# A change to a kernel

A Trainium2 kernel in Tile for eight cores. Each change is traced through the code before it is run; then its result is given, and at the end why.

## The inputs

From the reference program:

~~~python
D_MODEL = 4096
BATCH = 1
SEQ = 256
DEPTH = 1
MLA_HEADS = 16
Q_LORA_RANK = 1024
KV_LORA_RANK = 512
QK_NOPE_DIM = 128
QK_ROPE_DIM = 64
QK_HEAD_DIM = QK_NOPE_DIM + QK_ROPE_DIM
V_HEAD_DIM = 128
MLA_WIDTH = MLA_HEADS * V_HEAD_DIM
ROPE_THETA = 10000.0
Q_BLOCK = 128
DIL_GROUPS = ((128, 1), (512, 4), (2048, 16))
N_DIL_GROUPS = 3
DSWA_HEADS_PER_GROUP = 8
DSWA_HEADS = N_DIL_GROUPS * DSWA_HEADS_PER_GROUP
DSWA_HEAD_DIM = 128
DSWA_QKV_WIDTH = DSWA_HEADS * DSWA_HEAD_DIM
DSWA_WIDTH = DSWA_HEADS_PER_GROUP * DSWA_HEAD_DIM
REL_BUCKETS = 32
REL_MAX_DISTANCE = 1024
DEEPNORM_ALPHA = (2.0 * DEPTH) ** 0.25
DEEPNORM_BETA = (8.0 * DEPTH) ** -0.25
LN_EPS = 1e-5
RMS_EPS = 1e-6
NEG_INF = -1e30
IN_SPLITS = (
    Q_LORA_RANK,
    KV_LORA_RANK + QK_ROPE_DIM,
    DSWA_QKV_WIDTH,
    DSWA_QKV_WIDTH,
    DSWA_QKV_WIDTH,
    MLA_WIDTH,
    DSWA_WIDTH,
    D_MODEL,
    D_MODEL,
)
IN_WIDTH = sum(IN_SPLITS)
DSWA_V_START = IN_OFFSETS[3]
~~~

The reference program's inputs, by name, type and shape, before any split over the cores:

~~~text
x: bfloat16 [1, 256, 4096]
emb_ln_g: bfloat16 [4096]
emb_ln_b: bfloat16 [4096]
rel_bias: bfloat16 [32, 24]
w_in: bfloat16 [1, 4096, 22080]
q_a_norm_g: bfloat16 [1, 1024]
w_q_b: bfloat16 [1, 1024, 3072]
kv_a_norm_g: bfloat16 [1, 512]
w_kv_b: bfloat16 [1, 512, 4096]
w_o_mla: bfloat16 [1, 2048, 4096]
w_o_dswa: bfloat16 [1, 1024, 4096]
w_out: bfloat16 [1, 4096, 4096]
ln_g: bfloat16 [1, 4096]
ln_b: bfloat16 [1, 4096]
~~~

## The kernel

This version passes the check below.

~~~python
import math
import numpy as np
import ml_dtypes
from concourse import mybir, bass
BF = mybir.dt.bfloat16
F32 = mybir.dt.float32
ACT = mybir.ActivationFunctionType
ALU = mybir.AluOpType
AX = mybir.AxisListType
EN = mybir.EngineType
CORES = ("core_a", "core_b", "hbm")
GROUP = [list(range(8))]
ALPHA = 2.0 ** 0.25
S, D = 256, 4096
O_KV, O_DQ, O_DK, O_DV = 1024, 1600, 4672, 7744
O_GM, O_GD, O_RM, O_RD = 10816, 12864, 13888, 17984
def input_shard_spec():
    return {
        "x": (None, None, CORES),
        "emb_ln_g": (CORES,),
        "emb_ln_b": (CORES,),
        "w_q_b": (None, None, CORES),
        "w_kv_b": (None, None, CORES),
        "w_o_mla": (None, None, CORES),
        "w_o_dswa": (None, None, CORES),
        "w_out": (None, None, CORES),
        "rel_bias": (None, CORES),
        "ln_g": (None, CORES),
        "ln_b": (None, CORES),
    }
def _bias_select():
    rel = np.arange(-255, 256)
    n = np.abs(rel)
    nf = np.maximum(n, 1).astype(np.float32)
    large = 8 + (np.log(nf / np.float32(8)) / np.float32(math.log(1024 / 8)) * np.float32(8)).astype(np.int32)
    large = np.minimum(large, 15)
    bucket = np.where(rel > 0, 16, 0) + np.where(n < 8, n, large)
    m = np.zeros((35, 511), np.float32)
    m[bucket, np.arange(511)] = 1.0
    for g, (w, dil) in enumerate(((128, 1), (512, 4), (2048, 16))):
        half = w // (2 * dil)
        ok = (n % dil == 0) & (n // dil <= half)
        m[32 + g] = ~ok
    return m.astype(ml_dtypes.bfloat16)
def _group_select():
    m = np.zeros((3, 24), np.float32)
    for h in range(24):
        m[h // 8, h] = -1e30
    return m.astype(ml_dtypes.bfloat16)
def _rope_table():
    pos = np.arange(S, dtype=np.float32)
    inv = (1.0 / (np.float32(10000.0) ** (np.arange(0, 64, 2, dtype=np.float32) / np.float32(64)))).astype(np.float32)
    ang = (pos[:, None] * inv[None, :]).astype(np.float32)
    c, s = np.cos(ang).T, np.sin(ang).T
    cos = np.concatenate([c, c, c, c], 0)
    sin = np.concatenate([s, -s, s, -s], 0)
    return np.stack([cos, sin], 1).astype(np.float32)
def kernel(tc, ins, outs):
    nc = tc.nc
    pid = nc.partition_id()
    v, sc, te, gp, sy = nc.vector, nc.scalar, nc.tensor, nc.gpsimd, nc.sync
    out = outs[0][0]
    x = ins["x"][0]
    win = ins["w_in"][0]
    c_sel = nc.inline_tensor(_bias_select(), "bias_select")
    c_grp = nc.inline_tensor(_group_select(), "group_select")
    c_rope = nc.inline_tensor(_rope_table(), "rope_table")
    eye = np.eye(128, dtype=np.float32)
    c_id = nc.inline_tensor(np.concatenate([eye, eye[::-1]], 1).astype(ml_dtypes.bfloat16), "ident_flip")
    toe = nc.dram_tensor("toeplitz", [3, 511], BF)
    with tc.sbuf_pool(name="lay", bufs=1) as lay, \
            tc.sbuf_pool(name="one", bufs=1) as one, \
            tc.sbuf_pool(name="wp", bufs=7) as wp, \
            tc.sbuf_pool(name="tmp", bufs=2) as tmp, \
            tc.psum_pool(name="acc", bufs=4) as accp, \
            tc.psum_pool(name="att", bufs=2) as attp, \
            tc.psum_pool(name="tp", bufs=2) as tpp, \
            tc.manual_schedule(engines={EN.PE, EN.SP, EN.Activation, EN.DVE}):
        def T(shape, dt, name):
            return one.tile(shape, dt, name=name)
        def L(shape, dt, name, offset):
            return lay.tile(shape, dt, name=name, offset=offset)
        streams = iter(range(99))
        def gather(dst, src):
            with tc.collective(replica_groups=GROUP, shared_outs=[dst], sems=1, stream="s%d" % next(streams)) as cc:
                (r,) = cc.sems
                inc = cc.remote_dma_broadcast_einops(dst, src, remote_sem=r, repeat="R p f -> S p R f")
                cc.wait_inc(r, inc, acquire=[dst])
        def after(inst, other):
            tc.add_manual_dep(inst.ins, other.ins.name,
                              mybir.DependencyInfo(mybir.DependencyClass.Sync, mybir.DependencyReason.DATA),
                              reason="bandwidth")
        xo = L([128, 2, 512], BF, "xo", 66336)
        rows = T([8, 128], BF, "rows")
        rows2 = T([12, 128], BF, "rows2")
        ident_flip = T([128, 256], BF, "ident_flip")
        ident, flip = ident_flip[:, 0:128], ident_flip[:, 128:256]
        sy.dma_start(out=xo[:, 0, :], in_=x[0:128, :])
        sc.dma_start(out=xo[:, 1, :], in_=x[128:256, :])
        sc.dma_start(out=ident_flip[:], in_=c_id[:, :])
        sc.dma_start(out=rows[0:4, :], in_=ins["emb_ln_g"][:].rearrange("(a b) -> a b", b=128))
        sc.dma_start(out=rows[4:8, :], in_=ins["emb_ln_b"][:].rearrange("(a b) -> a b", b=128))
        wqk = L([128, 4, 1600], BF, "wqk", 0)
        for k in range(4):
            sy.dma_start(out=wqk[:, k, :], in_=win[bass.ds(pid * 512 + k * 128, 128), 0:1600])
        gp.dma_start(out=rows2[0:8, :], in_=ins["q_a_norm_g"][0].rearrange("(a b) -> a b", b=128))
        gp.dma_start(out=rows2[8:12, :], in_=ins["kv_a_norm_g"][0].rearrange("(a b) -> a b", b=128))
        sel = T([35, 511], BF, "sel")
        gp.dma_start(out=sel[:], in_=c_sel[:, :])
        hsel = T([35, 3], BF, "hsel")
        gp.dma_start(out=hsel[0:32, :], in_=ins["rel_bias"][:, :])
        gp.dma_start(out=hsel[32:35, :], in_=c_grp[:, bass.ds(pid * 3, 3)])
        def load_w(src, off, width, ks, kc, gates=()):
            res = []
            for i, k in enumerate(range(0, ks, kc)):
                t = wp.tile([128, kc, width], BF, name="w", tag="w")
                cols = src[k * 128:(k + kc) * 128, :] if off is None else src[k * 128:(k + kc) * 128, bass.ds(off, width)]
                d = sy.dma_start(out=t[:], in_=cols.rearrange("(k p) n -> p k n", p=128))
                for at, g in gates:
                    if at == i:
                        after(d, g)
                res.append(t)
            return lambda k: res[k // kc][:, k % kc, :]
        warm = T([128, 512], BF, "warm")
        v.memset(warm[:], 0.0)
        wact = T([128, 1], F32, "wact")
        sc.activation(wact[:], warm[:, 0:1], ACT.Exp)
        def warm_up(n):
            a = accp.tile([128, 512], F32, name="a", tag="acc")
            for _ in range(n):
                te.matmul(a[:], warm[:, 0:128], warm[:], start=True, stop=True)
        warm_up(9)
        stp = T([128, 2, 6], F32, "stp")
        for t in range(2):
            bn = v.bn_stats(stp[:, t, :], xo[:, t, :])
        stev = T([128, 8, 2, 6], F32, "stev")
        gather(stev[:].rearrange("p r t f -> p r (t f)"), stp[:].rearrange("p t f -> p (t f)"))
        nhalf = T([128, 2], F32, "nhalf")
        gp.memset(nhalf[:], -0.5)
        onesf = T([128, 128], F32, "onesf")
        gp.memset(onesf[:], 1.0)
        onesb = T([128, 1], BF, "onesb")
        gp.memset(onesb[:], 1.0)
        rs = L([128, 8, 442], F32, "rs", 12800)
        gp.memset(rs[:, :, 384:416], 0.0)
        gwb = T([128, 13, 2], F32, "gwb")
        gp.memset(gwb[:, 12, :], 0.0)
        gcol = T([128, 21], F32, "gcol")
        gp.memset(gcol[:, 20:21], 1.0)
        identf = T([128, 128], F32, "identf")
        gp.tensor_copy(identf[:], ident)
        prow = tpp.tile([128, 8], BF, name="prow", tag="tp")
        te.transpose(prow[:], rows[:], ident[0:8, 0:8])
        v.tensor_copy(gcol[:, 0:8], prow[:])
        xg = L([128, 2, 4, 258], BF, "xg", 62208)
        xg_ready = None
        gp.memset(xg[:, 1, :, 256:258], 0.0)
        for i in range(2):
            px = tpp.tile([128, 2, S], BF, name="px", tag="tp")
            for k in range(2):
                for t in range(2):
                    te.transpose(px[:, k, t * 128:(t + 1) * 128], xo[:, t, (2 * i + k) * 128:(2 * i + k + 1) * 128], ident)
            for k in range(2):
                sc.activation(xg[:, 0, 2 * i + k, 0:256], px[:, k, :], ACT.Copy, scale=gcol[:, 2 * i + k:2 * i + k + 1])
            for k in range(2):
                g = v.scalar_tensor_tensor(xg[:, 1, 2 * i + k, 0:256], px[:, k, :], gcol[:, 2 * i + k:2 * i + k + 1],
                                           xg[:, 0, 2 * i + k, 0:256], op0=ALU.mult, op1=ALU.subtract)
                xg_ready = xg_ready or g
        v.tensor_copy(xg[:, 0, :, 256], gcol[:, 0:4])
        v.tensor_copy(xg[:, 0, :, 257], gcol[:, 4:8])
        def bias_rows():
            pv = tpp.tile([3, 511], F32, name="pv", tag="tp")
            te.matmul(pv[:], hsel[:], sel[:], start=True, stop=True)
            vb = T([3, 511], BF, "vb")
            sc.copy(vb[:], pv[:])
            sc.dma_start(out=toe[:, :], in_=vb[:])
            prow = tpp.tile([128, 12], BF, name="prow", tag="tp")
            te.transpose(prow[:], rows2[:], ident[0:12, 0:12])
            v.tensor_copy(gcol[:, 8:20], prow[:])
        def qa_tiles(ms, hooks={}):
            accs = {m: accp.tile([128, 258], F32, name="a", tag="acc") for m in ms}
            for k in range(4):
                for m in ms:
                    mw = 128 if m < 12 else 64
                    for hl in range(2):
                        te.matmul(accs[m][0:mw, :], wqk[:, k, m * 128:m * 128 + mw], xg[:, hl, k, :],
                                  start=k == 0 and hl == 0, stop=k == 3 and hl == 1)
                if k in hooks:
                    hooks[k]()
            return accs
        def qa_evict(accs):
            for m, a in accs.items():
                mw = 128 if m < 12 else 64
                src = a[0:mw, 0:256].rearrange("p (s t) -> p s t", s=8)
                if m % 2 == 0:
                    d = v.tensor_copy(rs[0:mw, :, m * 32:(m + 1) * 32], src)
                    v.tensor_copy(gwb[0:mw, m, :], a[0:mw, 256:258])
                else:
                    sc.copy(rs[0:mw, :, m * 32:(m + 1) * 32], src)
                    sc.copy(gwb[0:mw, m, :], a[0:mw, 256:258])
            return d
        mv = T([128, 2, 2], F32, "mv")
        stc = T([128, 2, 8, 6], F32, "stc")
        rstd = T([128, 2], F32, "rstd")
        nmr = T([128, 2], F32, "nmr")
        hown = T([128, 2, 512], F32, "hown")
        hto = L([128, 4, S], BF, "hto", 70432)
        def h_transposed():
            v.tensor_copy(stc[:], stev[:].rearrange("p r t f -> p t r f"))
            for t in range(2):
                v.bn_aggr(mv[:, t, :], stc[:, t, :, :])
            v.tensor_scalar(rstd[:], mv[:, :, 1], 1e-5, None, op0=ALU.add)
            gp.tensor_tensor(rstd[:], rstd[:], nhalf[:], op=ALU.pow)
            v.scalar_tensor_tensor(nmr[:], mv[:, :, 0], -1.0, rstd[:], op0=ALU.mult, op1=ALU.mult)
            sc.activation(hown[:, 0, :], xo[:, 0, :], ACT.Identity, bias=nmr[:, 0:1], scale=rstd[:, 0:1])
            v.tensor_scalar(hown[:, 1, :], xo[:, 1, :], mv[:, 1, 0:1], rstd[:, 1:2], op0=ALU.subtract, op1=ALU.mult)
            for t in range(2):
                ph = tpp.tile([128, 4, 128], F32, name="ph", tag="tp")
                for k in range(4):
                    te.transpose(ph[:, k, :], hown[:, t, k * 128:(k + 1) * 128], identf[:])
                for k in range(4):
                    dst = hto[:, k, t * 128:(t + 1) * 128]
                    if t == 0:
                        v.tensor_scalar(dst, ph[:, k, :], gcol[:, k:k + 1], gcol[:, 4 + k:5 + k], op0=ALU.mult, op1=ALU.add)
                    else:
                        sc.activation(dst, ph[:, k, :], ACT.Identity, bias=gcol[:, 4 + k:5 + k], scale=gcol[:, k:k + 1])
        first = qa_tiles(range(4), {2: h_transposed})
        qa_evict(first)
        second = qa_tiles(range(4, 6))
        hT = L([128, 32, S], BF, "hT", 29056)
        gather(hT[:].rearrange("p (r k) f -> p r (k f)", k=4), hto[:].rearrange("p k f -> p (k f)"))
        bias_rows()
        last = qa_evict(second)
        w_dq = load_w(win, pid * 384 + O_DQ, 384, 32, 8, gates=((0, xg_ready), (2, last)))
        bias = T([128, 3, 2, S], BF, "bias")
        tap = toe[:, :]
        for t in range(2):
            src = bass.AP(tap.tensor, 128 - 128 * t, [[1, 128], [511, 3], [1, S]])
            sy.dma_start(out=bias[:, :, t, :], in_=src)
        rope = T([128, 2, S], F32, "rope")
        sy.dma_start(out=rope[:], in_=c_rope[:, :, :])
        w_dk = load_w(win, pid * 384 + O_DK, 384, 32, 8)
        qa_evict(qa_tiles(range(6, 8)))
        dgs = []
        for t in range(2):
            for col in (mv[:, t, 0:1], rstd[:, t:t + 1]):
                dgs.append(tmp.tile([128, 128], F32, name="dg", bufs=4))
                v.tensor_scalar(dgs[-1][:], ident, col, None, op0=ALU.mult)
        qa_evict(qa_tiles(range(8, 10)))
        pmr = attp.tile([128, 2, S], F32, name="pmr", tag="s")
        for t in range(2):
            for i in range(2):
                te.matmul(pmr[:, i, t * 128:(t + 1) * 128], onesf[:], dgs[2 * t + i][:], start=True, stop=True)
        qa_evict(qa_tiles(range(10, 12)))
        qa_evict(qa_tiles([12]))
        v.tensor_copy(rs[:, :, 416:442], gwb[:].rearrange("p m c -> p (m c)").unsqueeze(1).to_broadcast([128, 8, 26]))
        rcv = L([128, 8, 442], F32, "rcv", 45824)
        with tc.collective(replica_groups=GROUP, shared_outs=[rcv[:]], sems=1, stream="parts") as cc:
            (r,) = cc.sems
            inc = cc.remote_dma_broadcast_einops(rcv[:], rs[:], remote_sem=r, rearrange="R p S f -> S p R f")
            cc.wait_inc(r, inc, acquire=[rcv[:]])
        mr = T([128, 2, 32], F32, "mr")
        v.tensor_copy(mr[:], pmr[:, :, bass.ds(pid * 32, 32)])
        ropo = T([128, 2, 32], F32, "ropo")
        v.tensor_copy(ropo[:], rope[:, :, bass.ds(pid * 32, 32)])
        wqb = T([128, 8, 384], BF, "wqb")
        sy.dma_start(out=wqb[:], in_=ins["w_q_b"][0].rearrange("(k p) n -> p k n", p=128))
        wkvb = T([128, 4, 512], BF, "wkvb")
        sy.dma_start(out=wkvb[:], in_=ins["w_kv_b"][0].rearrange("(k p) n -> p k n", p=128))
        w_dv = load_w(win, pid * 384 + O_DV, 384, 32, 8)
        w_gm = load_w(win, pid * 256 + O_GM, 256, 32, 16)
        w_gd = load_w(win, pid * 128 + O_GD, 128, 32, 32)
        gbo = T([128, 2, 512], BF, "gbo")
        lngb = T([128, 2, 512], BF, "lngb")
        for i, (one_gb, last_gb) in enumerate((("emb_ln_g", "ln_g"), ("emb_ln_b", "ln_b"))):
            sy.dma_start(out=gbo[:, i, :], in_=ins[one_gb][:].partition_broadcast(128))
            sy.dma_start(out=lngb[:, i, :], in_=ins[last_gb][0].partition_broadcast(128))
        wom = L([128, 16, 512], BF, "wom", 0)
        sy.dma_start(out=wom[:], in_=ins["w_o_mla"][0].rearrange("(k p) n -> p k n", p=128))
        w_r = [[load_w(win, pid * 512 + O_RM, 256, 32, 16), load_w(win, pid * 512 + O_RD, 256, 32, 16)], None]
        def proj(w, cols, hooks={}):
            accs = [accp.tile([128, S], F32, name="a", tag="acc") for _ in cols]
            for c in range(4):
                for c0, a in zip(cols, accs):
                    for k in range(c * 8, c * 8 + 8):
                        te.matmul(a[:], w(k)[:, c0:c0 + 128], hT[:, k, :], start=k == 0, stop=k == 31)
                if c in hooks:
                    hooks[c]()
            return accs
        dqT = T([128, 3, S], BF, "dqT")
        dkT = T([128, 3, S], BF, "dkT")
        dvt = T([128, 2, 384], BF, "dvt")
        def tok(ap, n):
            return ap.unsqueeze(1).to_broadcast([128, n, 32])
        def feat(ap, n):
            return ap.unsqueeze(2).to_broadcast([128, n, 32])
        for j, a in enumerate(proj(w_dq, (0, 128, 256))):
            sc.activation(dqT[:, j, :], a[:], ACT.Copy, scale=128.0 ** -0.5)
        v.tensor_tensor(rcv[:, 0:4, :], rcv[:, 0:4, :], rcv[:, 4:8, :], op=ALU.add)
        v.tensor_tensor(rcv[:, 0:2, :], rcv[:, 0:2, :], rcv[:, 2:4, :], op=ALU.add)
        qk = T([128, 442], F32, "qk")
        v.tensor_tensor(qk[:], rcv[:, 0, :], rcv[:, 1, :], op=ALU.add)
        qk3 = qk[:, 0:416].rearrange("p (m t) -> p m t", t=32)
        gwr = qk[:, 416:442].rearrange("p (m c) -> p m c", c=2)
        u = T([128, 13, 32], F32, "u")
        v.tensor_tensor(u[:], tok(mr[:, 0, :], 13), feat(gwr[:, :, 0], 13), op=ALU.mult)
        v.tensor_tensor(u[:], qk3, u[:], op=ALU.subtract)
        v.tensor_tensor(u[:], u[:], tok(mr[:, 1, :], 13), op=ALU.mult)
        v.tensor_tensor(u[:], u[:], feat(gwr[:, :, 1], 13), op=ALU.add)
        sq = T([128, 12, 32], BF, "sq")
        sc.activation(sq[:], u[:, 0:12, :], ACT.Square)
        kt = T([64, 2, 32], F32, "kt")
        kpo = u[0:64, 12, :]
        v.tensor_tensor(kt[:, 0, :], kpo, ropo[0:64, 0, :], op=ALU.mult)
        v.tensor_tensor(kt[0:32, 1, :], u[32:64, 12, :], ropo[32:64, 1, :], op=ALU.mult)
        v.tensor_tensor(kt[32:64, 1, :], u[0:32, 12, :], ropo[0:32, 1, :], op=ALU.mult)
        v.tensor_tensor(u[0:64, 12, :], kt[:, 0, :], kt[:, 1, :], op=ALU.add)
        v.tensor_copy(u[64:128, 12, :], u[0:64, 12, :])
        v.tensor_tensor(u[:, 0:12, :], u[:, 0:12, :], feat(gcol[:, 8:20], 12), op=ALU.mult)
        rr = T([32, 2], F32, "rr")
        dr = T([32, 2, 32], F32, "dr")
        def sums():
            pss = tpp.tile([32, 2], F32, name="pss", tag="tp")
            for m in range(12):
                i = 0 if m < 8 else 1
                te.matmul(pss[:, i:i + 1], sq[:, m, :], onesb[:], start=m in (0, 8), stop=m in (7, 11))
            v.tensor_scalar(rr[:, 0:1], pss[:, 0:1], 1.0 / 1024, 1e-6, op0=ALU.mult, op1=ALU.add)
            v.tensor_scalar(rr[:, 1:2], pss[:, 1:2], 1.0 / 512, 1e-6, op0=ALU.mult, op1=ALU.add)
            gp.tensor_tensor(rr[:], rr[:], nhalf[0:32, :], op=ALU.pow)
            for i in range(2):
                v.tensor_scalar(dr[:, i, :], ident[0:32, 0:32], rr[:, i:i + 1], None, op0=ALU.mult)
        apk = T([128, 2, 13, 32], BF, "apk")
        aev = L([128, 8, 2, 13, 32], BF, "aev", 45824)
        def normed():
            pr = tpp.tile([128, 2, 32], F32, name="pr", tag="tp")
            te.matmul(pr[:], onesf[0:32, :], dr[:], start=True, stop=True)
            v.tensor_tensor(u[:, 0:8, :], u[:, 0:8, :], tok(pr[:, 0, :], 8), op=ALU.mult)
            v.tensor_tensor(u[:, 8:12, :], u[:, 8:12, :], tok(pr[:, 1, :], 4), op=ALU.mult)
            v.tensor_copy(apk[:, 0, :, :], u[:])
            v.tensor_tensor(apk[:, 1, :, :], u[:], apk[:, 0, :, :], op=ALU.subtract)
            gather(aev[:].rearrange("p r h m t -> p r (h m t)"), apk[:].rearrange("p h m t -> p (h m t)"))
        for j, a in enumerate(proj(w_dk, (0, 128, 256), {1: sums, 2: normed})):
            sc.copy(dkT[:, j, :], a[:])
        wpe = L([128, 8, 2, 64], BF, "wpe", 70432)
        sc.copy(wpe[:], wqb[:].rearrange("p k (h n) -> p k h n", h=2)[:, :, :, 128:192])
        opf = T([128, 3, 2, 66], F32, "opf")
        opk = opf[:].bitcast(BF)
        mds, ps, pts = {}, {}, {}
        def dil_s(j):
            s = attp.tile([128, 2, S], F32, name="s", tag="s")
            for t in range(2):
                te.matmul(s[:, t, :], dqT[:, j, t * 128:(t + 1) * 128], dkT[:, j, :], start=True, stop=False)
                te.matmul(s[:, t, :], flip, bias[:, j, t, :], start=False, stop=True)
            md = tmp.tile([128, 2, 2], F32, name="md", bufs=3)
            nm = tmp.tile([128, 2], F32, name="nm")
            v.reduce_max(md[:, :, 0], s[:], axis=AX.X)
            v.tensor_scalar(nm[:], md[:, :, 0], -1.0, None, op0=ALU.mult)
            p = tmp.tile([128, 2, S], BF, name="p")
            for t in range(2):
                sc.activation(p[:, t, :], s[:, t, :], ACT.Exp, bias=nm[:, t:t + 1], accum_out=md[:, t, 1:2])
            mds[j], ps[j] = md, p
        def transposed(j, scale=False):
            p = ps[j]
            pT = tpp.tile([128, 2, S], BF, name="pT", tag="tp")
            for t in range(2):
                for kt in range(2):
                    te.transpose(pT[:, kt, t * 128:(t + 1) * 128], p[:, t, kt * 128:(kt + 1) * 128], ident)
            pTs = tmp.tile([128, 2, S], BF, name="pTs", bufs=3)
            v.tensor_copy(pTs[:], pT[:])
            pts[j] = pTs
        def dil_o(j):
            rd = tmp.tile([128, 2], F32, name="rd")
            v.reciprocal(rd[:], mds[j][:, :, 1])
            o = attp.tile([128, 2, 128], F32, name="o", tag="s")
            for t in range(2):
                for kt in range(2):
                    te.matmul(o[:, t, :], pts[j][:, kt, t * 128:(t + 1) * 128], dvt[:, kt, j * 128:(j + 1) * 128],
                              start=kt == 0, stop=kt == 1)
            for t in range(2):
                v.tensor_scalar(opk[:, j, t, 0:128], o[:, t, :], rd[:, t:t + 1], None, op0=ALU.mult)
            v.tensor_copy(opf[:, j, :, 64:66], mds[j][:])
        dil_s(0)
        dil_s(1)
        accs = [accp.tile([128, 384], F32, name="a", tag="acc") for _ in range(2)]
        for c in range(4):
            for t in range(2):
                for k in range(c * 8, c * 8 + 8):
                    te.matmul(accs[t][:], hT[:, k, t * 128:(t + 1) * 128], w_dv(k), start=k == 0, stop=k == 31)
            if c == 0:
                transposed(0)
                transposed(1)
                dil_s(2)
            if c == 2:
                transposed(2)
        for t in range(2):
            sc.copy(dvt[:, t, :], accs[t][:])
        def split(hi, lo, src):
            sc.copy(hi, src)
            v.tensor_tensor(lo, src, hi, op=ALU.subtract)
        qn = L([128, 2, 2, S], BF, "qn", 62208)
        kn = L([128, 2, 2, S], BF, "kn", 64256)
        qpe = T([128, 2, S], BF, "qpe")
        vm = T([128, 2, 2, 128], BF, "vm")
        ta = L([128, 2, S], F32, "ta", 66336)
        def q_pe():
            a = accp.tile([128, S], F32, name="a", tag="acc")
            for k in range(8):
                for hl in range(2):
                    te.matmul(a[:], wpe[:, k, :, :].rearrange("p h n -> p (h n)"), aev[:, :, hl, k, :],
                              start=k == 0 and hl == 0, stop=k == 7 and hl == 1)
            return a
        def q_rope(a):
            v.tensor_tensor(ta[:, 0, :], a[:], rope[:, 0, :], op=ALU.mult)
            for b in range(4):
                o0, i0 = 32 * b, 32 * (b ^ 1)
                v.tensor_tensor(ta[o0:o0 + 32, 1, :], a[i0:i0 + 32, :], rope[i0:i0 + 32, 1, :], op=ALU.mult)
            v.tensor_tensor(ta[:, 0, :], ta[:, 0, :], ta[:, 1, :], op=ALU.add)
            split(qpe[:, 0, :], qpe[:, 1, :], ta[:, 0, :])
        def q_nope(h):
            a = accp.tile([128, S], F32, name="a", tag="acc")
            for k in range(8):
                for hl in range(2):
                    te.matmul(a[:], wqb[:, k, h * 192:h * 192 + 128], aev[:, :, hl, k, :],
                              start=k == 0 and hl == 0, stop=k == 7 and hl == 1)
            split(qn[:, h, 0, :], qn[:, h, 1, :], a[:])
        def k_nope(h):
            a = accp.tile([128, S], F32, name="a", tag="acc")
            for k in range(4):
                for hl in range(2):
                    te.matmul(a[:], wkvb[:, k, h * 256:h * 256 + 128], aev[:, :, hl, 8 + k, :],
                              start=k == 0 and hl == 0, stop=k == 3 and hl == 1)
            split(kn[:, h, 0, :], kn[:, h, 1, :], a[:])
        a = q_pe()
        for j in range(3):
            dil_o(j)
        q_rope(a)
        oev = L([128, 8, 3, 2, 66], F32, "oev", 16384)
        gather(oev[:].rearrange("p r a t f -> p r (a t f)"), opf[:].rearrange("p a t f -> p (a t f)"))
        ckh = L([128, 4, S], BF, "ckh", 68384)
        for k in range(4):
            sc.copy(ckh[:, k, :].rearrange("p (r t) -> p r t", t=32), aev[:, :, 0, 8 + k, :])
        q_nope(0)
        k_nope(0)
        q_nope(1)
        def mla_s(h):
            s = attp.tile([128, 2, S], F32, name="s", tag="s")
            for t in range(2):
                ts_ = slice(t * 128, (t + 1) * 128)
                p0 = slice(64 * h, 64 * h + 64)
                for i, (ql, kl) in enumerate(((0, 0), (0, 1), (1, 0))):
                    te.matmul(s[:, t, :], qn[:, h, ql, ts_], kn[:, h, kl, :], start=i == 0, stop=False)
                for i, (ql, kl) in enumerate(((0, 0), (0, 1), (1, 0))):
                    te.matmul(s[:, t, :], qpe[p0, ql, ts_], aev[p0, :, kl, 12, :], start=False, stop=i == 2)
            mx = tmp.tile([128, 2], F32, name="mx")
            v.reduce_max(mx[:], s[:], axis=AX.X)
            nm = tmp.tile([128, 2], F32, name="nm")
            v.tensor_scalar(nm[:], mx[:], -(192.0 ** -0.5), None, op0=ALU.mult)
            den = tmp.tile([128, 2], F32, name="den")
            p = tmp.tile([128, 2, S], BF, name="p")
            for t in range(2):
                sc.activation(p[:, t, :], s[:, t, :], ACT.Exp, bias=nm[:, t:t + 1], scale=192.0 ** -0.5,
                              accum_out=den[:, t:t + 1])
            rd = tmp.tile([128, 2], F32, name="rd")
            v.reciprocal(rd[:], den[:])
            for t in range(2):
                v.tensor_scalar(p[:, t, :], p[:, t, :], rd[:, t:t + 1], None, op0=ALU.mult)
            ps["m", h] = p
        sgm = T([128, 3, S], F32, "sgm")
        def gate(j, a):
            th = tmp.tile([128, S], F32, name="th", tag="f1", bufs=3)
            sc.activation(th[:], a[:], ACT.Tanh, scale=0.5)
            v.scalar_tensor_tensor(sgm[:, j, :], th[:], 1.0, a[:], op0=ALU.add, op1=ALU.mult)
        gam = T([128, 2, S], BF, "gam")
        def mla_o(h):
            o = attp.tile([128, S], F32, name="o", tag="s")
            for kt in range(2):
                te.matmul(o[:], vm[:, kt, h, :], pts["m", h][:, kt, :], start=kt == 0, stop=kt == 1)
            v.scalar_tensor_tensor(gam[:, h, :], sgm[:, h, :], 0.5, o[:], op0=ALU.mult, op1=ALU.mult)
        mla_s(0)
        k_nope(1)
        wv = wkvb[:].rearrange("p k (h n) -> p k h n", h=2)[:, :, :, 128:256]
        for t in range(2):
            a = accp.tile([128, 2, 128], F32, name="a", tag="acc")
            for k in range(4):
                te.matmul(a[:], ckh[:, k, t * 128:(t + 1) * 128], wv[:, k, :, :], start=k == 0, stop=k == 3)
            sc.copy(vm[:, t, :, :], a[:])
        mla_s(1)
        for j, a in enumerate(proj(w_gm, (0, 128), {1: lambda: transposed(("m", 0)), 2: lambda: transposed(("m", 1))})):
            gate(j, a)
        minef = T([128, 3, 2, 66], F32, "minef")
        mine = minef[:].bitcast(BF)
        oflat = oev[:].rearrange("p r a t f -> p (r a t f)")
        for g in range(3):
            v.tensor_copy(minef[:, g, :, :].rearrange("p t f -> p (t f)"), oflat[:, bass.ds(pid * 132 + g * 1056, 132)])
        wod = L([128, 8, 512], BF, "wod", 16384)
        sy.dma_start(out=wod[:], in_=ins["w_o_dswa"][0].rearrange("(k p) n -> p k n", p=128))
        w_r[1] = [load_w(win, pid * 512 + (O_RM + 256), 256, 32, 16), load_w(win, pid * 512 + (O_RD + 256), 256, 32, 16)]
        wo_r = ins["w_out"][0].rearrange("(r c p) n -> c p r n", c=4, p=128)
        w_out = []
        for c in range(4):
            t = wp.tile([128, 8, 512], BF, name="w", tag="w")
            sy.dma_start(out=t[:], in_=wo_r[c])
            w_out.append(t)
        gev = T([128, 8, 2, S], BF, "gev")
        def mla_out():
            mla_o(0)
            mla_o(1)
            gather(gev[:].rearrange("p r a f -> p r (a f)"), gam[:].rearrange("p a f -> p (a f)"))
        gate(2, proj(w_gd, (0,), {0: mla_out})[0])
        mden = minef[:, :, :, 64:66]
        M = T([128, 2], F32, "M")
        v.tensor_tensor(M[:], mden[:, 0, :, 0], mden[:, 1, :, 0], op=ALU.max)
        v.tensor_tensor(M[:], M[:], mden[:, 2, :, 0], op=ALU.max)
        eg = T([128, 3, 2], F32, "eg")
        for g in range(3):
            v.tensor_tensor(eg[:, g, :], mden[:, g, :, 0], M[:], op=ALU.subtract)
        sc.activation(eg[:], eg[:], ACT.Exp)
        v.tensor_tensor(eg[:], eg[:], mden[:, :, :, 1], op=ALU.mult)
        es = T([128, 2], F32, "es")
        v.reduce_sum(es[:], eg[:].rearrange("p g t -> p t g"), axis=AX.X)
        v.reciprocal(es[:], es[:])
        for g in range(3):
            v.tensor_tensor(eg[:, g, :], eg[:, g, :], es[:], op=ALU.mult)
        bm = T([128, 2, 128], F32, "bm")
        bmb = T([128, 2, 128], BF, "bmb")
        for t in range(2):
            v.tensor_scalar(bm[:, t, :], mine[:, 0, t, 0:128], eg[:, 0, t:t + 1], None, op0=ALU.mult)
            v.scalar_tensor_tensor(bm[:, t, :], mine[:, 1, t, 0:128], eg[:, 1, t:t + 1], bm[:, t, :],
                                   op0=ALU.mult, op1=ALU.add)
            v.scalar_tensor_tensor(bmb[:, t, :], mine[:, 2, t, 0:128], eg[:, 2, t:t + 1], bm[:, t, :],
                                   op0=ALU.mult, op1=ALU.add)
        for t in range(2):
            v.tensor_tensor(hown[:, t, :], hown[:, t, :], gbo[:, 0, :], op=ALU.mult)
            v.tensor_tensor(hown[:, t, :], hown[:, t, :], gbo[:, 1, :], op=ALU.add)
            v.tensor_scalar(hown[:, t, :], hown[:, t, :], ALPHA, None, op0=ALU.mult)
        rT = T([128, 8, S], BF, "rT")
        def merge_gate(i, cc, hooks={}):
            for j, a in enumerate(proj(w_r[cc][i], (0, 128), hooks)):
                sc.activation(rT[:, 4 * i + 2 * cc + j, :], a[:], ACT.Tanh, scale=0.5)
        mev = [L([128, 8, S], BF, "mev%d" % c, 45824 + 4096 * c) for c in range(4)]
        def y(c):
            am = accp.tile([128, S], F32, name="a", tag="acc")
            for k in range(16):
                te.matmul(am[:], wom[:, k, c * 128:(c + 1) * 128], gev[:, k // 2, k % 2, :], start=k == 0, stop=k == 15)
            ad = accp.tile([128, S], F32, name="a", tag="acc")
            for k in range(8):
                te.matmul(ad[:], wod[:, k, c * 128:(c + 1) * 128], dev[:, k, :], start=k == 0, stop=k == 7)
            m1 = tmp.tile([128, S], F32, name="m1", tag="f1", bufs=3)
            m2 = tmp.tile([128, S], F32, name="m2", tag="f1", bufs=3)
            mg = tmp.tile([128, S], BF, name="mg")
            v.scalar_tensor_tensor(m1[:], rT[:, c, :], 1.0, am[:], op0=ALU.add, op1=ALU.mult)
            v.scalar_tensor_tensor(m2[:], rT[:, 4 + c, :], 1.0, ad[:], op0=ALU.add, op1=ALU.mult)
            v.tensor_tensor(mg[:], m1[:], m2[:], op=ALU.add)
            gather(mev[c][:], mg[:])
        gad = T([128, S], BF, "gad")
        dev = T([128, 8, S], BF, "dev")
        def mixed():
            pb = tpp.tile([128, S], BF, name="pb", tag="tp")
            for t in range(2):
                te.transpose(pb[:, t * 128:(t + 1) * 128], bmb[:, t, :], ident)
            v.scalar_tensor_tensor(gad[:], sgm[:, 2, :], 0.5, pb[:], op0=ALU.mult, op1=ALU.mult)
            gather(dev[:], gad[:])
        merge_gate(0, 0, {1: mixed})
        merge_gate(1, 0)
        y(0)
        y(1)
        merge_gate(0, 1)
        merge_gate(1, 1)
        y(2)
        y(3)
        def w_out_mm(a, t, c):
            for rr in range(8):
                te.matmul(a[:], mev[c][:, rr, t * 128:(t + 1) * 128], w_out[c][:, rr, :],
                          start=c == 0 and rr == 0, stop=c == 3 and rr == 7)
        def finish(t, a):
            z = L([128, 512], F32, "z%d" % t, 2048 * t)
            v.scalar_tensor_tensor(z[:], a[:], 0.5, hown[:, t, :], op0=ALU.mult, op1=ALU.add)
            sz = tmp.tile([128, 6], F32, name="sz")
            v.bn_stats(sz[:], z[:])
            szev = tmp.tile([128, 8, 6], F32, name="szev")
            gather(szev[:], sz[:])
            mz = tmp.tile([128, 2], F32, name="mz")
            v.bn_aggr(mz[:], szev[:])
            rz = tmp.tile([128, 1], F32, name="rz")
            v.tensor_scalar(rz[:], mz[:, 1:2], 1e-5, None, op0=ALU.add)
            gp.tensor_tensor(rz[:], rz[:], nhalf[:, 0:1], op=ALU.pow)
            zn = L([128, 2, 256], BF, "zn%d" % t, 4096 + 1024 * t)
            for i in range(2):
                cs = slice(i * 256, (i + 1) * 256)
                v.scalar_tensor_tensor(z[:, cs], z[:, cs], mz[:, 0:1], lngb[:, 0, cs], op0=ALU.subtract, op1=ALU.mult)
                v.scalar_tensor_tensor(zn[:, i, :], z[:, cs], rz[:], lngb[:, 1, cs], op0=ALU.mult, op1=ALU.add)
                zev = L([128, 8, 256], BF, "zev%d%d" % (t, i), 29056 + 4096 * (2 * t + i))
                gather(zev[:], zn[:, i, :])
                (sy, sc)[i].dma_start(
                    out=out[t * 128:(t + 1) * 128, :].rearrange("p (r h f) -> h p r f", h=2, f=256)[i], in_=zev[:])
        a0 = accp.tile([128, 512], F32, name="a", tag="acc")
        a1 = accp.tile([128, 512], F32, name="a", tag="acc")
        for c in range(4):
            w_out_mm(a0, 0, c)
        finish(0, a0)
        for c in range(4):
            w_out_mm(a1, 1, c)
        finish(1, a1)
~~~

## The check

Each version is built for the chip and then run in the instruction-level simulator with its race detector on. The run must end, and the outputs must be finite and agree with the reference within bounds. A version can fail by a data race, a semaphore race, a deadlock, NaN or inf, wrong values, a read of memory that it has not written, or a refusal by the build. The simulator fills memory that was never written with NaN and refuses most reads of bytes that still belong to an earlier tile. Tile gives a tile its slot at its first write; tiles of one tag take their slots in the order in which the code first writes them, while other ready work may be reordered; a deadlock over slots is found when the kernel is built.

## Change 1, to the kernel above

~~~diff
--- before.py
+++ after.py
@@ -97,19 +97,14 @@
         ident, flip = ident_flip[:, 0:128], ident_flip[:, 128:256]
         sy.dma_start(out=xo[:, 0, :], in_=x[0:128, :])
         sc.dma_start(out=xo[:, 1, :], in_=x[128:256, :])
+        sc.dma_start(out=rows[0:4, :], in_=ins["emb_ln_g"][:].rearrange("(a b) -> a b", b=128))
         sc.dma_start(out=ident_flip[:], in_=c_id[:, :])
-        sc.dma_start(out=rows[0:4, :], in_=ins["emb_ln_g"][:].rearrange("(a b) -> a b", b=128))
         sc.dma_start(out=rows[4:8, :], in_=ins["emb_ln_b"][:].rearrange("(a b) -> a b", b=128))
         wqk = L([128, 4, 1600], BF, "wqk", 0)
-        for k in range(4):
-            sy.dma_start(out=wqk[:, k, :], in_=win[bass.ds(pid * 512 + k * 128, 128), 0:1600])
-        gp.dma_start(out=rows2[0:8, :], in_=ins["q_a_norm_g"][0].rearrange("(a b) -> a b", b=128))
-        gp.dma_start(out=rows2[8:12, :], in_=ins["kv_a_norm_g"][0].rearrange("(a b) -> a b", b=128))
-        sel = T([35, 511], BF, "sel")
-        gp.dma_start(out=sel[:], in_=c_sel[:, :])
-        hsel = T([35, 3], BF, "hsel")
-        gp.dma_start(out=hsel[0:32, :], in_=ins["rel_bias"][:, :])
-        gp.dma_start(out=hsel[32:35, :], in_=c_grp[:, bass.ds(pid * 3, 3)])
+        def load_wqk(k):
+            return sy.dma_start(out=wqk[:, k, :], in_=win[bass.ds(pid * 512 + k * 128, 128), 0:1600])
+        load_wqk(0)
+        load_wqk(1)
         def load_w(src, off, width, ks, kc, gates=()):
             res = []
             for i, k in enumerate(range(0, ks, kc)):
@@ -135,6 +130,8 @@
             bn = v.bn_stats(stp[:, t, :], xo[:, t, :])
         stev = T([128, 8, 2, 6], F32, "stev")
         gather(stev[:].rearrange("p r t f -> p r (t f)"), stp[:].rearrange("p t f -> p (t f)"))
+        after(load_wqk(2), bn)
+        load_wqk(3)
         nhalf = T([128, 2], F32, "nhalf")
         gp.memset(nhalf[:], -0.5)
         onesf = T([128, 128], F32, "onesf")
@@ -154,6 +151,8 @@
         v.tensor_copy(gcol[:, 0:8], prow[:])
         xg = L([128, 2, 4, 258], BF, "xg", 62208)
         xg_ready = None
+        v.tensor_copy(xg[:, 0, :, 256], gcol[:, 0:4])
+        v.tensor_copy(xg[:, 0, :, 257], gcol[:, 4:8])
         gp.memset(xg[:, 1, :, 256:258], 0.0)
         for i in range(2):
             px = tpp.tile([128, 2, S], BF, name="px", tag="tp")
@@ -166,8 +165,6 @@
                 g = v.scalar_tensor_tensor(xg[:, 1, 2 * i + k, 0:256], px[:, k, :], gcol[:, 2 * i + k:2 * i + k + 1],
                                            xg[:, 0, 2 * i + k, 0:256], op0=ALU.mult, op1=ALU.subtract)
                 xg_ready = xg_ready or g
-        v.tensor_copy(xg[:, 0, :, 256], gcol[:, 0:4])
-        v.tensor_copy(xg[:, 0, :, 257], gcol[:, 4:8])
         def bias_rows():
             pv = tpp.tile([3, 511], F32, name="pv", tag="tp")
             te.matmul(pv[:], hsel[:], sel[:], start=True, stop=True)
@@ -177,6 +174,22 @@
             prow = tpp.tile([128, 12], BF, name="prow", tag="tp")
             te.transpose(prow[:], rows2[:], ident[0:12, 0:12])
             v.tensor_copy(gcol[:, 8:20], prow[:])
+        dq_t = []
+        def load_dq(i):
+            dq_t.append(wp.tile([128, 8, 384], BF, name="w", tag="w"))
+            return sy.dma_start(out=dq_t[-1][:], in_=win[i * 1024:(i + 1) * 1024, bass.ds(pid * 384 + O_DQ, 384)]
+                                .rearrange("(k p) n -> p k n", p=128))
+        def w_dq(k):
+            return dq_t[k // 8][:, k % 8, :]
+        after(load_dq(0), xg_ready)
+        load_dq(1)
+        sel = T([35, 511], BF, "sel")
+        sy.dma_start(out=sel[:], in_=c_sel[:, :])
+        hsel = T([35, 3], BF, "hsel")
+        sy.dma_start(out=hsel[0:32, :], in_=ins["rel_bias"][:, :])
+        sy.dma_start(out=hsel[32:35, :], in_=c_grp[:, bass.ds(pid * 3, 3)])
+        sy.dma_start(out=rows2[0:8, :], in_=ins["q_a_norm_g"][0].rearrange("(a b) -> a b", b=128))
+        sy.dma_start(out=rows2[8:12, :], in_=ins["kv_a_norm_g"][0].rearrange("(a b) -> a b", b=128))
         def qa_tiles(ms, hooks={}):
             accs = {m: accp.tile([128, 258], F32, name="a", tag="acc") for m in ms}
             for k in range(4):
@@ -229,9 +242,9 @@
         second = qa_tiles(range(4, 6))
         hT = L([128, 32, S], BF, "hT", 29056)
         gather(hT[:].rearrange("p (r k) f -> p r (k f)", k=4), hto[:].rearrange("p k f -> p (k f)"))
-        bias_rows()
         last = qa_evict(second)
-        w_dq = load_w(win, pid * 384 + O_DQ, 384, 32, 8, gates=((0, xg_ready), (2, last)))
+        after(load_dq(2), last)
+        load_dq(3)
         bias = T([128, 3, 2, S], BF, "bias")
         tap = toe[:, :]
         for t in range(2):
@@ -239,8 +252,8 @@
             sy.dma_start(out=bias[:, :, t, :], in_=src)
         rope = T([128, 2, S], F32, "rope")
         sy.dma_start(out=rope[:], in_=c_rope[:, :, :])
-        w_dk = load_w(win, pid * 384 + O_DK, 384, 32, 8)
         qa_evict(qa_tiles(range(6, 8)))
+        bias_rows()
         dgs = []
         for t in range(2):
             for col in (mv[:, t, 0:1], rstd[:, t:t + 1]):
@@ -253,12 +266,13 @@
                 te.matmul(pmr[:, i, t * 128:(t + 1) * 128], onesf[:], dgs[2 * t + i][:], start=True, stop=True)
         qa_evict(qa_tiles(range(10, 12)))
         qa_evict(qa_tiles([12]))
-        v.tensor_copy(rs[:, :, 416:442], gwb[:].rearrange("p m c -> p (m c)").unsqueeze(1).to_broadcast([128, 8, 26]))
+        whole = v.tensor_copy(rs[:, :, 416:442], gwb[:].rearrange("p m c -> p (m c)").unsqueeze(1).to_broadcast([128, 8, 26]))
         rcv = L([128, 8, 442], F32, "rcv", 45824)
         with tc.collective(replica_groups=GROUP, shared_outs=[rcv[:]], sems=1, stream="parts") as cc:
             (r,) = cc.sems
             inc = cc.remote_dma_broadcast_einops(rcv[:], rs[:], remote_sem=r, rearrange="R p S f -> S p R f")
             cc.wait_inc(r, inc, acquire=[rcv[:]])
+        w_dk = load_w(win, pid * 384 + O_DK, 384, 32, 8, gates=((0, whole),))
         mr = T([128, 2, 32], F32, "mr")
         v.tensor_copy(mr[:], pmr[:, :, bass.ds(pid * 32, 32)])
         ropo = T([128, 2, 32], F32, "ropo")
@@ -339,7 +353,7 @@
             v.tensor_copy(apk[:, 0, :, :], u[:])
             v.tensor_tensor(apk[:, 1, :, :], u[:], apk[:, 0, :, :], op=ALU.subtract)
             gather(aev[:].rearrange("p r h m t -> p r (h m t)"), apk[:].rearrange("p h m t -> p (h m t)"))
-        for j, a in enumerate(proj(w_dk, (0, 128, 256), {1: sums, 2: normed})):
+        for j, a in enumerate(proj(w_dk, (0, 128, 256), {0: sums, 1: normed})):
             sc.copy(dkT[:, j, :], a[:])
         wpe = L([128, 8, 2, 64], BF, "wpe", 70432)
         sc.copy(wpe[:], wqb[:].rearrange("p k (h n) -> p k h n", h=2)[:, :, :, 128:192])
@@ -476,7 +490,6 @@
             for kt in range(2):
                 te.matmul(o[:], vm[:, kt, h, :], pts["m", h][:, kt, :], start=kt == 0, stop=kt == 1)
             v.scalar_tensor_tensor(gam[:, h, :], sgm[:, h, :], 0.5, o[:], op0=ALU.mult, op1=ALU.mult)
-        mla_s(0)
         k_nope(1)
         wv = wkvb[:].rearrange("p k (h n) -> p k h n", h=2)[:, :, :, 128:256]
         for t in range(2):
@@ -484,6 +497,7 @@
             for k in range(4):
                 te.matmul(a[:], ckh[:, k, t * 128:(t + 1) * 128], wv[:, k, :, :], start=k == 0, stop=k == 3)
             sc.copy(vm[:, t, :, :], a[:])
+        mla_s(0)
         mla_s(1)
         for j, a in enumerate(proj(w_gm, (0, 128), {1: lambda: transposed(("m", 0)), 2: lambda: transposed(("m", 1))})):
             gate(j, a)
~~~

### Trace

1. The diff, hunk by hunk.
 - Hunk 1: the `rows[0:4]` DMA moves ahead of `ident_flip` on the ACT queue. `load_wqk` is defined and slices 0 and 1 are loaded on SP. The gpsimd loads of `rows2`, `sel`, `hsel` are removed.
 - Hunk 2: `after(load_wqk(2), bn)` and `load_wqk(3)` follow the stats gather.
 - Hunks 3 and 4: the two copies into `xg[:, 0, :, 256]` and `257` move ahead of the `px` loop.
 - Hunk 5: `load_dq` is defined with tag "w" (7 slots), tiles 0 and 1 are loaded, then `sel`, `hsel`, `rows2` on SP.
 - Hunk 6: `bias_rows()` leaves its place after the `hT` gather; `load_dq(2)` and `load_dq(3)` replace the old `load_w`.
 - Hunk 7: `w_dk` leaves; `bias_rows()` now stands after `qa_evict(qa_tiles(range(6, 8)))`.
 - Hunk 8: `whole` names the last copy into `rs`; `w_dk` loads after the "parts" collective, gated on `whole`.
 - Hunk 9: hooks of the dk projection become `{0: sums, 1: normed}`.
 - Hunks 10 and 11: `mla_s(0)` moves after `k_nope(1)` and the `vm` loop.

2. `wqk`. The tile is [128, 4, 1600] bf16, 12800 bytes at offset 0. Slices k = 0, 1, 2, 3 are each written once. Slice 2 waits on `bn`, the second `bn_stats`, which reads `xo`. `xo[:, 0]` is the first SP load and `xo[:, 1]` an ACT load, both issued before. Does `bn` wait on anything behind slice 2? It reads only `xo`, so the gate opens. The first reader, `qa_tiles(range(4))`, comes after all four writes in the code.

3. `rows`. The `prow` transpose reads `rows[:]` and `ident[0:8, 0:8]`; all three ACT DMAs precede it in code. The swap changes no bytes.

4. `xg`. It occupies 2·4·258·2 = 4128 bytes from 62208, ending at 66336 where `xo` starts. The moved copies read `gcol[:, 0:8]`, written by `v.tensor_copy(gcol[:, 0:8], prow[:])` just above on DVE. They write columns 256 and 257 of plane 0; the loop writes columns 0:256, and plane 1's columns come from the gpsimd memset. All 258 columns are written before the matmuls of `qa_tiles`.

5. `load_dq`. Does `w_dq(k)` resolve? Tile i holds rows i·1024 to (i+1)·1024, so k = 0 takes tile 0 row 0, k = 15 takes tile 1 row 7, and k = 31 takes tile 3 row 7. All four are appended before `proj(w_dq, ...)`. `xg_ready` is set at i = 0, k = 0 and depends on `px`, `xo` and `gcol`, not on SP traffic behind it. `last` is the copy for m = 4, on DVE; it needs `second`, whose inputs `wqk` and `xg` were loaded earlier on SP. No cycle here.

6. Slots of tag "w". First writes run dq0-dq3, dk0-dk3, then dv, gm and so on. dq0-dq3 and dk0-dk2 fill 7 slots; dk3 needs dq0 released, after the dq projection. That projection needs `hT` and the dq tiles, none of which is behind dk3 on SP. The order of the tag matches the SP order, so this closes. dk0 waits for `whole`, a DVE copy that needs `gwb` from the accumulators of m = 0..12; these need only `wqk` and `xg`.

7. `sel`, `hsel`, `rows2`. They are now issued on SP before `load_dq(2)`. `hsel` is [35, 3]: rows 0:32 and 32:35 are both written. `rows2` is [12, 128]: 0:8 and 8:12. `bias_rows` reads these names only when called, later.

8. `toe`. The writer is inside `bias_rows`: `sc.dma_start(out=toe[:, :], in_=vb[:])`. The reader is `sy.dma_start(out=bias[:, :, t, :], in_=src)` with `src = bass.AP(tap.tensor, 128 - 128 * t, [[1, 128], [511, 3], [1, S]])`. Does the write still stand before the read?
 - In the old order: gather `hT`, `bias_rows()`, `last`, dq loads, bias loads. The write came first.
 - In the new order: gather `hT`, `last`, `load_dq(2)`, `load_dq(3)`, bias loads t = 0 and 1, `rope` load, `qa_tiles(range(6, 8))` and its evictions, then `bias_rows()`.
 - So both bias DMAs are traced while `toe` has no write at all. `toe` is made by `nc.dram_tensor("toeplitz", [3, 511], BF)` with no contents, and no other line writes it.

9. Could the tracked dependencies still order the read after the write? Dependencies follow program order: with the read first, the edge is write-after-read, so the ACT DMA into `toe` waits for the SP reads. No `after` call ties the bias loads to `bias_rows`. SP is under `manual_schedule`, so its DMAs stay in code order. The edge points the wrong way.

10. Extent of the read. For t = 0 the offset is 128 and partition p reads elements 128+p to 383+p of each of three rows of 511; p = 127 ends at 510. For t = 1 the offset is 0. All these bytes lie inside `toe` and all are unwritten. The simulator fills such memory with NaN. `bias` would then enter `te.matmul(s[:, t, :], flip, bias[:, j, t, :], start=False, stop=True)`, so every score of the dilated heads would be spoiled: the memory fault is primary and NaN its consequence.

11. `gcol[:, 8:20]`, also written in `bias_rows`. The reader is `feat(gcol[:, 8:20], 12)` in the `u` chain after the dq projection, still behind the new call. It closes. The "tp" tiles `pv` and `prow` rotate among two slots after the `ph` tiles, whose readers are earlier in code.

12. Hooks 0 and 1 of the dk projection. `sums` reads `sq`, produced from `rcv` ahead in code; `normed` reads `dr`, produced by `sums`. `pss` and `pr` use the two "tp" slots. `normed` feeds `aev`, used first in `q_pe`. Each producer is emitted before its consumer, and none of them needs the dk accumulators.

13. `mla_s(0)` moved. It reads `qn[:, 0]`, `kn[:, 0]`, `qpe`, `aev`, all written above. The `vm` loop between uses "acc" and `ckh`, written before. `ps["m", 0]` is set before `transposed(("m", 0))`. Two "p" slots serve heads 0 and 1, after the dilated `p` tiles had their transposes emitted. This closes.

14. Weighing. Only step 8 leaves a fault, and it is certain on every schedule: the SP reads of `toe` stand before its sole write. Since the conflict is ordered as write-after-read, a data race ranks lower. NaN in the scores is the downstream form and the nearest alternative report. The forecast is a failure by reading DRAM that was never written.

Verdict before the run: it reads memory that it has not written, or goes out of bounds (chance of passing: 3 in 100).

### Result

The version produced NaN or inf.

~~~text
concourse.bass_interp.WorkerFailure: Worker process crashed during simulation: 1 (exit code 1), 2 (exit code 1), 3 (exit code 1), 4 (exit code 1), 5 (exit code 1), 6 (exit code 1), 7 (exit code 1), 8 (exit code 1)
Worker 1 raised bass_rust.NonfiniteError: toeplitz has 98304 nan elements, 100%
(The other workers' errors are in this exception's `raised`, and on stderr.)
~~~

## Trying a fix

Step 8 found this fault. The message names `toeplitz`, the DRAM tensor `toe`, and 98304 NaN elements are 128 · 3 · 256, one bias DMA's whole read. A repair must put both loads after the `toe` write in `bias_rows()`; moving them keeps the change's late call.

~~~diff
--- before.py
+++ after.py
@@ -246,13 +246,13 @@
         after(load_dq(2), last)
         load_dq(3)
-        bias = T([128, 3, 2, S], BF, "bias")
-        tap = toe[:, :]
-        for t in range(2):
-            src = bass.AP(tap.tensor, 128 - 128 * t, [[1, 128], [511, 3], [1, S]])
-            sy.dma_start(out=bias[:, :, t, :], in_=src)
         rope = T([128, 2, S], F32, "rope")
         sy.dma_start(out=rope[:], in_=c_rope[:, :, :])
         qa_evict(qa_tiles(range(6, 8)))
         bias_rows()
+        bias = T([128, 3, 2, S], BF, "bias")
+        tap = toe[:, :]
+        for t in range(2):
+            src = bass.AP(tap.tensor, 128 - 128 * t, [[1, 128], [511, 3], [1, S]])
+            sy.dma_start(out=bias[:, :, t, :], in_=src)
         dgs = []
         for t in range(2):
~~~

The `toe` write now precedes both reads, so Tile makes each SP load wait for the ACT DMA. That write needs `sel` and `hsel`, loaded earlier on SP, and the accumulators need nothing queued behind the bias loads, so no cycle appears. `w_dk` still follows, with its seven "w" slots in the same order. No tile is added. A fault in the later hooks or the moved `mla_s(0)` could have been hidden, but the recount shows none. Chance of passing: 90 in 100.

The patched version passed the check.

The run confirms that both `bias` loads need only stand behind `bias_rows()`; the patched version was not run on a chip. The patch cures the fault. The only wait it adds is that of the `bias` loads for the `toe` write, and the later SP loads queue behind it. The late call, loads, gates and hooks stay, and `rope` now goes ahead of `bias` on SP. No other place reads `toe`. The moved `mla_s(0)` and the earlier hooks passed with the rest, but no run tested them alone.

## Why change 1 failed

The rule comes from Tile's tracking in program order: a read waits for a write only when that write is traced before it. `toe` has no contents of its own and one write, so the place of the call `bias_rows()` decides. In the original kernel it stood before the loop, and the read followed the write. The Trainium skill's DMA page makes the first DMA's completion semaphore the ordering a reader needs.

On a chip this would do harm too (not run): the printed order makes the loads fetch whatever HBM held at `toe`, so the dilated attention scores would get a meaningless bias.

The trace in hindsight. The forecast was right in the cause but not in the class: the run was reported as NaN or inf, which step 14 had placed second to a read of unwritten memory. Step 8 decided the cause, and step 9 correctly found that the dependency can only run from read to write. Step 14 is false in the class it forecasts and in the place where it expects the NaN: the NaN was reported on the DRAM source itself, and no score is named. Step 10's extents recount correctly: p = 127 at offset 128 ends at element 510. The patched version keeps the new loads, gates, hooks and moved `mla_s(0)`, which bears out the conclusions of steps 2 to 7 and 11 to 13 for the simulator only. Two clauses there are false without changing them. In step 5 `xg` is not loaded on SP but written by ACT, DVE and Pool instructions. In step 6 the tile dq0 has its last reader in the first quarter (`c == 0`) of the dq projection, not at its end.

To carry over. When a call that fills a DRAM scratch tensor is moved, find every load built from that tensor, including one through a hand-made `bass.AP`, and check that the sole write still precedes it in the code.
